# Reordering of the last gate tile's products and the output-weight schedule, moving the branch scaling to ScalarE, and a reduce-based form of the sink maximum

A Trainium2 kernel in raw Bass, reviewed for correctness before it was run.

## The reference

~~~python
import math
import jax, jax.numpy as jnp
from jax import lax
import numpy as np
D_MODEL = 1024
BATCH = 1
SEQ = 1024
DEPTH = 1
HEAD_DIM = 64
SWA_Q_HEADS = 8
SWA_KV_HEADS = 2
SWA_WINDOW = 128
DIL_HEADS = 4
DIL_PAIRS = ((128, 1), (512, 4), (2048, 16))
MEM_HEADS = 4
MEM_LEN = 256
BLOCK = 128
ROPE_THETA = 10000.0
LN_EPS = 1e-5
RMS_EPS = 1e-6
DEEPNORM_ALPHA = (2 * DEPTH) ** 0.25
DEEPNORM_BETA = (8 * DEPTH) ** -0.25
W_A = SWA_Q_HEADS * HEAD_DIM
W_KV_A = SWA_KV_HEADS * HEAD_DIM
W_B = DIL_HEADS * HEAD_DIM
W_C = MEM_HEADS * HEAD_DIM
D_MIX = W_A + W_B + W_C
IN_SPLITS = (W_A, W_KV_A, W_KV_A, W_B, W_B, W_B, W_C, D_MIX)
D_IN = sum(IN_SPLITS)
kernel_name = "hymba_swa_sink_dilated_mem_deepnorm"
def rope_tables(seq_len):
    pos = jnp.arange(seq_len, dtype=jnp.float32)
    inv = ROPE_THETA ** (-jnp.arange(0, HEAD_DIM, 2, dtype=jnp.float32) / HEAD_DIM)
    ang = pos[:, None] * inv[None, :]
    ang = jnp.concatenate([ang, ang], axis=-1)
    return jnp.cos(ang), jnp.sin(ang)
def apply_rope(t, cos, sin):
    tf = t.astype(jnp.float32)
    half = HEAD_DIM // 2
    rot = jnp.concatenate([-tf[..., half:], tf[..., :half]], axis=-1)
    return (tf * cos[None, :, None, :] + rot * sin[None, :, None, :]).astype(t.dtype)
def banded_causal_attention(q, k, v, max_dist, sinks=None):
    N, L, H, D = q.shape
    Hkv = k.shape[2]
    G = H // Hkv
    n_blk = -(-L // BLOCK)
    pad = n_blk * BLOCK - L
    if pad:
        q, k, v = [jnp.pad(t, ((0, 0), (0, pad), (0, 0), (0, 0))) for t in (q, k, v)]
    qb = q.reshape(N, n_blk, BLOCK, Hkv, G, D)
    kb = k.reshape(N, n_blk, BLOCK, Hkv, D)
    vb = v.reshape(N, n_blk, BLOCK, Hkv, D)
    def with_prev(t):
        prev = jnp.pad(t, ((0, 0), (1, 0), (0, 0), (0, 0), (0, 0)))[:, :-1]
        return jnp.concatenate([prev, t], axis=2)
    kk, vv = with_prev(kb), with_prev(vb)
    s = jnp.einsum('nbqhgd,nbkhd->nbhgqk', qb, kk,
                   preferred_element_type=jnp.float32) * (D ** -0.5)
    qi = jnp.arange(BLOCK)[:, None]
    kj = jnp.arange(2 * BLOCK)[None, :]
    dist = qi + BLOCK - kj
    band = (dist >= 0) & (dist <= max_dist)
    blk = jnp.arange(n_blk)[:, None, None]
    mask = band[None] & ((blk > 0) | (kj >= BLOCK)[None])
    s = jnp.where(mask[None, :, None, None], s, -jnp.inf)
    m = s.max(axis=-1)
    if sinks is not None:
        sink = sinks.astype(jnp.float32).reshape(Hkv, G)[None, None, :, :, None]
        m = jnp.maximum(m, sink)
    p = jnp.exp(s - m[..., None])
    denom = p.sum(axis=-1)
    if sinks is not None:
        denom = denom + jnp.exp(sink - m)
    o = jnp.einsum('nbhgqk,nbkhd->nbqhgd', (p / denom[..., None]).astype(v.dtype), vv)
    lse = m + jnp.log(denom)
    o = o.reshape(N, n_blk * BLOCK, H, D)[:, :L]
    lse = lse.transpose(0, 1, 4, 2, 3).reshape(N, n_blk * BLOCK, H)[:, :L]
    return o, lse
def dilated_attention(q, k, v):
    B, S, H, D = q.shape
    outs, lses = [], []
    for window, dil in DIL_PAIRS:
        Ls = S // dil
        def to_stream(t):
            return t.reshape(B, Ls, dil, H, D).transpose(0, 2, 1, 3, 4).reshape(B * dil, Ls, H, D)
        o, lse = banded_causal_attention(to_stream(q), to_stream(k), to_stream(v), window // dil)
        outs.append(o.reshape(B, dil, Ls, H, D).transpose(0, 2, 1, 3, 4).reshape(B, S, H, D))
        lses.append(lse.reshape(B, dil, Ls, H).transpose(0, 2, 1, 3).reshape(B, S, H))
    w = jax.nn.softmax(jnp.stack(lses), axis=0)
    o = jnp.einsum('pbsh,pbshd->bshd', w, jnp.stack(outs).astype(jnp.float32))
    return o.astype(q.dtype)
def memory_attention(q, mk, mv):
    s = jnp.einsum('bshd,bmhd->bhsm', q, mk, preferred_element_type=jnp.float32) * (HEAD_DIM ** -0.5)
    p = jax.nn.softmax(s, axis=-1)
    return jnp.einsum('bhsm,bmhd->bshd', p.astype(mv.dtype), mv)
def rms_normalize(t):
    tf = t.astype(jnp.float32)
    return tf * lax.rsqrt(jnp.mean(tf * tf, axis=-1, keepdims=True) + RMS_EPS)
def layer_norm(t, gain, bias):
    tf = t.astype(jnp.float32)
    mu = jnp.mean(tf, axis=-1, keepdims=True)
    var = jnp.mean(jnp.square(tf - mu), axis=-1, keepdims=True)
    return (tf - mu) * lax.rsqrt(var + LN_EPS) * gain.astype(jnp.float32) + bias.astype(jnp.float32)
def setup_inputs(seed: int = 0) -> dict:
    key = jax.random.key(seed)
    ks = jax.random.split(key, 10)
    x = jax.random.normal(ks[0], (BATCH, SEQ, D_MODEL), jnp.float32)
    mem = jax.random.normal(ks[1], (BATCH, MEM_LEN, D_MODEL), jnp.float32)
    w_in = jax.random.normal(ks[2], (DEPTH, D_MODEL, D_IN), jnp.float32) * D_MODEL ** -0.5
    b_in = 0.02 * jax.random.normal(ks[3], (DEPTH, D_IN), jnp.float32)
    w_mem = jax.random.normal(ks[4], (DEPTH, D_MODEL, 2 * W_C), jnp.float32) * D_MODEL ** -0.5
    attn_sinks = 0.5 * jax.random.normal(ks[5], (DEPTH, SWA_Q_HEADS), jnp.float32)
    g_branch = 1.0 + 0.05 * jax.random.normal(ks[6], (DEPTH, D_MIX), jnp.float32)
    w_out = (jax.random.normal(ks[7], (DEPTH, D_MIX, D_MODEL), jnp.float32)
             * D_MIX ** -0.5 * DEEPNORM_BETA)
    ln_gain = 1.0 + 0.05 * jax.random.normal(ks[8], (DEPTH, D_MODEL), jnp.float32)
    ln_bias = 0.02 * jax.random.normal(ks[9], (DEPTH, D_MODEL), jnp.float32)
    return {"x": x, "mem": mem, "w_in": w_in, "b_in": b_in, "w_mem": w_mem,
            "attn_sinks": attn_sinks, "g_branch": g_branch, "w_out": w_out,
            "ln_gain": ln_gain, "ln_bias": ln_bias}
def reference(x, mem, w_in, b_in, w_mem, attn_sinks, g_branch, w_out, ln_gain, ln_bias):
    B, S, _ = x.shape
    M = mem.shape[1]
    cos, sin = rope_tables(S)
    split_idx = [int(i) for i in np.cumsum(IN_SPLITS)[:-1]]
    def heads(t, n):
        return t.reshape(t.shape[0], t.shape[1], n, HEAD_DIM)
    for l in range(DEPTH):
        h = jnp.einsum('bsd,de->bse', x, w_in[l]) + b_in[l]
        qa, ka, va, qb, kb, vb, qc, z = jnp.split(h, split_idx, axis=-1)
        oa, _ = banded_causal_attention(apply_rope(heads(qa, SWA_Q_HEADS), cos, sin),
                                        apply_rope(heads(ka, SWA_KV_HEADS), cos, sin),
                                        heads(va, SWA_KV_HEADS),
                                        SWA_WINDOW - 1, attn_sinks[l])
        ob = dilated_attention(apply_rope(heads(qb, DIL_HEADS), cos, sin),
                               apply_rope(heads(kb, DIL_HEADS), cos, sin),
                               heads(vb, DIL_HEADS))
        mkv = jnp.einsum('bmd,de->bme', mem, w_mem[l])
        mk, mv = jnp.split(mkv, 2, axis=-1)
        oc = memory_attention(heads(qc, MEM_HEADS), heads(mk, MEM_HEADS), heads(mv, MEM_HEADS))
        y = jnp.concatenate([rms_normalize(oa.reshape(B, S, W_A)),
                             rms_normalize(ob.reshape(B, S, W_B)),
                             rms_normalize(oc.reshape(B, S, W_C))], axis=-1)
        y = y * g_branch[l].astype(jnp.float32) * jax.nn.silu(z.astype(jnp.float32))
        y = jnp.einsum('bse,ed->bsd', y.astype(x.dtype), w_out[l])
        x = layer_norm(DEEPNORM_ALPHA * x + y, ln_gain[l], ln_bias[l]).astype(x.dtype)
    return x
_drawn_inputs = setup_inputs
def setup_inputs(seed=0):
    import zlib
    import numpy as np
    out = dict(_drawn_inputs(seed))
    spreads = {}
    factors = {'attn_sinks': 8.0, 'g_branch': 3.866, 'ln_bias': 2.858}
    for name, (base, spread) in spreads.items():
        noise = np.random.default_rng([zlib.crc32(name.encode()), seed]).standard_normal(out[name].shape)
        drawn = base * np.exp(spread * noise) if base else spread * noise
        out[name] = __import__('jax').numpy.asarray(drawn.astype(out[name].dtype))
    for name, factor in factors.items():
        out[name] = (out[name] * factor).astype(out[name].dtype)
    return out
~~~

## The kernel before

This version passed the check below.

Parts that the change does not touch are left out, as marked.

~~~python
from contextlib import ExitStack
import numpy as np
import concourse.bass as bass
from concourse import mybir
F32 = mybir.dt.float32
F32R = mybir.dt.float32r
ALU = mybir.AluOpType
ACT = mybir.ActivationFunctionType
AX = mybir.AxisListType
P = 128
SEQ = 1024
DM = 1024
MEM = 256
NB = SEQ // P
NBM = MEM // P
KT = DM // P
HD = 64
HA, GA = 8, 2
HB = 4
HC = 4
WINDOW = 128
PAIRS = ((128, 1), (512, 4), (2048, 16))
DEPTH = 1
ALPHA = float((2 * DEPTH) ** 0.25)
RMS_EPS = 1e-6
LN_EPS = 1e-5
SCALE = HD ** -0.5
MASKED = -1e30
C = 256
HALF = 512
VW = HD + 2
POOL_COLS = 320
W_A, W_KV, W_B, W_C = HA * HD, GA * HD, HB * HD, HC * HD
COL_QA, COL_KA, COL_VA = 0, W_A, W_A + W_KV
COL_QB = COL_VA + W_KV
COL_KB, COL_VB = COL_QB + W_B, COL_QB + 2 * W_B
COL_QC = COL_VB + W_B
COL_Z = COL_QC + W_C
QKV = COL_Z
FT = (W_A + W_B + W_C) // P
GROUP = 4
TURNED = ("mk", "qc", "kb", "q")
# ... lines 43 to 58 left out
UNITS = units()
UB = len(UNITS) // NB
CLASSES, CP = 4, P // 4
FAR = {4: 3, 5: 4, 6: 4, 7: 6}
QO = 6
GATE_ITERATIONS = 2
FIRST_PIECES = ((0, 1), (1, 2), (2, 4), (4, 8))
PREPARED = {3: (4, (5, 6, 6, 7)), 4: (8, (9, 9, 10, 10)), 5: (11, (11, 11, 12, 12)), 6: (13, (13, 13, 14, 14)),
            7: (18, (18, 19, 19, 20)), 8: (22, (22, 23, 23, 24)), "g0": (26, (27, 27)), "g1": (27, (28, 28))}
QS = 4
QUERIES_AT = 28
GATES = 2 * FT
LAST_TILE_AT = 2 * GATE_ITERATIONS * (FT - 1)
WO_AT = [LAST_TILE_AT + at for at in (1, 2, 2, 3, 3, 4, 6, 8)]
BRANCHES = ((0, W_A), (W_A, W_B), (W_A + W_B, W_C))
BRANCH_TILES = [list(range(lo // P, (lo + n) // P)) for lo, n in BRANCHES]
OUT_ITERATIONS = (7, 7, 7, 7, 8, 9, 5, 4)
OUT_AT = [LAST_TILE_AT + 5]
for i in range(1, NB):
    OUT_AT.append(max(OUT_AT[-1] + OUT_ITERATIONS[i - 1], UB * (i + 1) + (6 if i < NB - 1 else 1)))
def branch_done(i, j):
    return max(u for u, unit in enumerate(UNITS) if unit[0] == "abc"[j] and unit[1] == i) + 4
RMS_AT = {(i, j): max(OUT_AT[i] - 6 + j, branch_done(i, j)) for i in range(1, NB - 1) for j in range(3)}
RMS_AT.update({(0, j): OUT_AT[0] - before for j, before in enumerate((7, 4, 0))})
RMS_AT.update({(NB - 1, j): branch_done(NB - 1, j) for j in range(3)})
SCALE_AT = {key: v if key[0] == NB - 1 else v + 1 for key, v in RMS_AT.items()}
Y_AT = {key: v + 1 for key, v in SCALE_AT.items()}
YSPLIT_AT = {key: v if key[0] == NB - 1 else v + 2 for key, v in Y_AT.items()}
BY_BRANCH = (0, NB - 1)
RES_AT = [{i: OUT_AT[i] + (n if i in BY_BRANCH else -(-n // 2)) - 1 for i, n in enumerate(OUT_ITERATIONS)},
          {i: OUT_AT[i] + n for i, n in enumerate(OUT_ITERATIONS)}]
STATS_AT = RES_AT[1]
NORM_AT = {i: v + 1 for i, v in RES_AT[1].items()}
NORM_AT[NB - 2] = YSPLIT_AT[NB - 1, 2]
for table in (RMS_AT, SCALE_AT, Y_AT, YSPLIT_AT, NORM_AT):
    assert [table[key] for key in sorted(table)] == sorted(table.values())
ITERATIONS = max(NORM_AT.values()) + 1
def halves_at(v):
    n, step = divmod(v, GATE_ITERATIONS)
    if v in (LAST_TILE_AT + 3, LAST_TILE_AT + 4):
        return [v - LAST_TILE_AT - 3 + GATES - 2]
    return [n] if step == GATE_ITERATIONS - 1 and 0 <= n < GATES - 2 else []
FAR_VALUES_AT = 6
GATE_LOAD_AT = [4 * f - 4 for f in range(FT)]
WO_LOAD_AT = [LAST_TILE_AT + k // 2 for k in range(FT)]
def stage_at(v, table):
    return [key for key, at in sorted(table.items()) if at == v]
def wo_tiles(v):
    return [k for k in range(FT) if WO_AT[k] == v]
def out_order(i):
    halves_of = [[0, 1]] if i in BY_BRANCH else [[0], [1]]
# ... lines 110 to 190 left out
def layer(nc, x, x_t, mem_t, w_qkv, w_gate, w_mem, b_in, sinks, g_branch, w_out, ln_gain, ln_bias,
# ... lines 192 to 196 left out
    with ExitStack() as ctx:
        def sem(name):
            return ctx.enter_context(nc.semaphore(name))
# ... lines 200 to 221 left out
        rope_parts, keys_rotated = sem("rope_parts"), sem("keys_rotated")
        turn_parts, turn_rotated = sem("turn_parts"), sem("turn_rotated")
        turn_rounded, turn_split = sem("turn_rounded"), sem("turn_split")
        keys_rounded, negated, gate_exp = sem("keys_rounded"), sem("negated"), sem("gate_exp")
        gate_logged, gate_sigmoid, gate_done = sem("gate_logged"), sem("gate_sigmoid"), sem("gate_done")
        row_max, picked, far_merged = sem("row_max"), sem("picked"), sem("far_merged")
        neg_max, sink_gap_ready, sink_exp_ready = sem("neg_max"), sem("sink_gap_ready"), sem("sink_exp_ready")
        probs_ready, pv_done, den_sum = sem("probs_ready"), sem("pv_done"), sem("den_sum")
        den_rcp, o_done, ones_set = sem("den_rcp"), sem("o_done"), sem("ones_set")
        squares, rms_logged, rms_ready = sem("squares"), sem("rms_logged"), sem("rms_ready")
        o_scaled, y_rounded, y_split = sem("o_scaled"), sem("y_rounded"), sem("y_split")
        wo_rounded, wo_split = sem("wo_rounded"), sem("wo_split")
        res_sum, ln_part, ln_stats = sem("res_sum"), sem("ln_part"), sem("ln_stats")
# ... lines 235 to 312 left out
        ident = at("ident", [P, P], F32, Region(nbytes(P)).base)
        def small(name, *shape):
            return at(name, [P, *shape], F32, Region(-(-nbytes(*shape) // 32) * 32).base)
        turn_bias = small("turn_bias", 5, 2)
        z_bias, neg_z_bias = small("z_bias", FT), small("neg_z_bias", FT)
        g_col = small("g_col", FT)
        sink_row, neg_sink = small("sink_row", HA), small("neg_sink", HA)
        mx = small("mx", 2, 2)
        nb = small("nb", 4, 2)
        gap, gap_exp = small("gap", 4, 2), small("gap_exp", 4, 2)
        den_all, rden = small("den_all", 4, 2), small("rden", 4, 2)
        sq = small("sq", 2, 3)
        rms_log, rms = small("rms_log", 2, 3), small("rms", 2, 3)
# ... lines 326 to 329 left out
        wide = [ctx.enter_context(nc.psum_tensor(f"wide{b}", [P, HALF], F32)) for b in range(3)]
        narrow = [ctx.enter_context(nc.psum_tensor(f"narrow{b}", [P, HALF], F32)) for b in range(2)]
        long_ps = [ctx.enter_context(nc.psum_tensor(f"long_ps{b}", [P, HALF], F32)) for b in range(2)]
        o_ps = ctx.enter_context(nc.psum_tensor("o_ps", [P, HALF], F32))
        first_ps = [long_ps[0], long_ps[1], o_ps, narrow[1]]
        def f32(ap):
            return ap.bitcast(F32)
        def bank_of(ring, turns, key):
            n = turns[key]
            return n, ring[n % len(ring)]
# ... lines 340 to 343 left out
        def key_dst(k):
            c, i = jobs[plan.key_jobs[k]]
            return k_a[:, :, i * P:(i + 1) * P], GA
        def v_tile(u, t, hh):
            kind, _, h0, _, _ = UNITS[u]
            h = h0 + hh
# ... lines 350 to 352 left out
            return (v_b if kind == "b" else v_c)[:, t, h, :]
        def q_cols(u, hh):
            kind, _, h0, _, _ = UNITS[u]
            return {"a": 0, "b": W_A, "c": W_A + W_B}[kind] + (h0 + hh) * HD
# ... lines 357 to 383 left out
        def _(sp):
# ... lines 385 to 416 left out
            with nc.allow_non_contiguous_dma(reason="one value per partition"):
                sp.dma_start(z_bias[:, :], b_in[0, COL_Z:].rearrange("(f p) -> p f", p=P))\
                  .then_inc(gate_cols_in, 16)
                sp.dma_start(g_col[:, :], g_branch[0].rearrange("(f p) -> p f", p=P))\
                  .then_inc(gate_cols_in, 16)
            sp.dma_start(sink_row[:, :], sinks[0].partition_broadcast(P)).then_inc(sinks_in, 16)
            sp.dma_start(mask_a[:, :], mask_a_d).then_inc(mask_a_in, 16)
            sp.dma_start(pick[:, :], pick_d).then_inc(mask_a_in, 16)
# ... lines 425 to 436 left out
            def load_turned_keys(n):
                c, i = jobs[n]
                sp.wait_ge(*spills(n))
                for half in range(2):
                    for piece in range(2):
# ... lines 442 to 445 left out
                        else:
                            row = piece * HD + half * HD // 2
                            dst = k_b[row:row + HD // 2, :, i * C:(i + 1) * C]
                            src = kb_spill[i, half, :, cols].rearrange("(h d) t -> d h t", d=HD // 2)
                        sp.dma_start(f32(dst), src).then_inc(turned_keys_in, 16)
            def store_values():
                sp.wait_ge(first_read, 4)
# ... lines 453 to 497 left out
            def load_wo(k):
                if k < FT - 1:
                    sp.wait_ge(x_used, k + 1)
                else:
                    sp.wait_ge(gate_full, GATES)
                sp.dma_start(wo_raw[:, k, :], w_out[0, k * P:(k + 1) * P, :]).then_inc(wo_in[k], 16)
            def load_residual(i):
# ... lines 505 to 518 left out
            for v in range(ITERATIONS + 3):
# ... lines 520 to 529 left out
                if v == WO_LOAD_AT[FT - 1]:
                    sp.dma_start(gain[:, :], ln_gain[0].partition_broadcast(P)).then_inc(ln_in, 16)
                    sp.dma_start(bias[:, :], ln_bias[0].partition_broadcast(P)).then_inc(ln_in, 16)
                    load_residual(0)
                    load_residual(1)
# ... lines 535 to 542 left out
        def _(pe):
            def first_chunk():
                s = slot_of(0)
                for k in range(KT):
# ... lines 547 to 550 left out
                    for i in range(NB):
# ... lines 552 to 562 left out
                        if k == KT - 1 and i % 2:
                            mm.then_inc(first_full, 1)
            def project(n):
                c, i = jobs[n]
# ... lines 567 to 573 left out
                if kinds[c][0] in TURNED:
                    cols = slice(i * C, (i + 1) * C)
                    for half in range(2):
                        dst, f = bank[:, half * C:(half + 1) * C], slice(half * P, (half + 1) * P)
                        for k in range(KT):
# ... lines 579 to 584 left out
                            mm = pe.matmul(dst, w_lo[s][:, k, f], t_hi[:, k, cols], start=False, stop=(k == KT - 1))
                    mm.then_inc(wide_full, 1)
                    return
                cols = slice(i * P, (i + 1) * P)
                for h in range(2):
                    pe.wait_ge(chunk_rounded, 2 * (c - 1) + h + 1)
                    pe.wait_ge(chunk_split, 4 * (c - 1) + 2 * (h + 1))
                    for k in range(h * KT // 2, (h + 1) * KT // 2):
# ... lines 593 to 595 left out
                        mm = pe.matmul(dst, t_lo[:, k, cols], w_hi[s][:, k, :], start=False, stop=(k == KT - 1))
                mm.then_inc(wide_full, 1)
            def transpose_keys(k):
                _, heads = key_dst(k)
# ... lines 600 to 612 left out
                {"job": project, "keys": transpose_keys}[what](n)
            def wait_gate_split(f):
                if f < 2:
                    pe.wait_ge(first_gates_split, 2 * (f + 1))
                else:
                    pe.wait_ge(gate_split, f - 1)
            def last_gate_products(k):
                f = FT - 1
                if k == 0:
                    pe.wait_ge(gate_rounded, f + 1)
                    wait_gate_split(f)
                for h in range(2):
                    if k == 0:
                        pe.wait_ge(gate_done, 2 * f + h - 1)
                    cols = slice(h * HALF, (h + 1) * HALF)
                    dst = long_ps[h][:, :]
                    pe.matmul(dst, g_hi[f % 2][:, k, :], x_hi[:, k, cols], start=(k == 0), stop=False)
                    pe.matmul(dst, g_hi[f % 2][:, k, :], x_lo[:, k, cols], start=False, stop=False)
                    mm = pe.matmul(dst, g_lo[f % 2][:, k, :], x_hi[:, k, cols], start=False, stop=(k == KT - 1))
                    if k == KT - 1:
                        mm.then_inc(gate_full, 1)
                if k < KT - 1:
                    mm.then_inc(x_used, 1)
            def gate_products(v, part):
                n, step = divmod(v, GATE_ITERATIONS)
                f, h = divmod(n, 2)
                shares = 2 * GATE_ITERATIONS
                share = 2 * step + part
                if f == FT - 1:
                    last_gate_products(shares * h + share)
                    return
                if share == 0:
                    pe.wait_ge(gate_rounded, f + 1)
                    wait_gate_split(f)
                    if n >= 2:
                        pe.wait_ge(gate_done, n - 1)
# ... lines 649 to 654 left out
                if share == shares - 1:
                    mm.then_inc(gate_full, 1)
            def score(u):
                kind, i, h0, heads, nk = UNITS[u]
# ... lines 659 to 667 left out
                for c, (lo, hi) in enumerate(key_chunks(u)):
                    _, bank = bank_of(wide, plan.wide, ("scores", u, c))
                    for hh in range(heads):
# ... lines 671 to 679 left out
                        mm = pe.matmul(dst, q[:, hh, P:2 * P], keys, start=False, stop=True)
                    mm.then_inc(wide_full, 1)
            def transpose_probs(u):
                pe.wait_ge(probs_ready, u + 1)
# ... lines 684 to 691 left out
            def times_v(u):
# ... lines 693 to 711 left out
                for g, (_, n) in enumerate(groups):
                    w, h = plan.pt[u, 0] % 4, UNITS[u][2]
                    at_col = (UNITS[u][4] - far_tiles(u) + g) * P
                    for c in range(CLASSES):
                        rows = slice(c * CP, (c + 1) * CP)
                        mm = pe.matmul(o_ps[rows, 0:VW], prob_t[w][0:n * CP, at_col + c * CP:at_col + (c + 1) * CP],
                                       v_far[0:n * CP, g, c, h, :], start=False, stop=(g == len(groups) - 1),
                                       tile_position=(0, c * CP))
                mm.then_inc(pv_done, 1)
            def transpose_y(i, j):
                pe.wait_ge(o_scaled, 3 * i + j + 1)
                n, bank = bank_of(narrow, plan.narrow, ("y", i, j))
                pe.wait_ge(narrow_read[n % 2], n // 2)
                for c, f in enumerate(BRANCH_TILES[j]):
                    t = pe.transpose(bank[:, c * P:(c + 1) * P], qo[:, i % QO, f * P:(f + 1) * P], ident[:, :])
                t.then_inc(narrow_full, 1)
            def out_products(i, v, part):
                order = out_order(i)
                quarters = 4 * OUT_ITERATIONS[i]
# ... lines 731 to 733 left out
                for n in range(first * len(order) // quarters, end * len(order) // quarters):
# ... lines 735 to 740 left out
                    if p == 0 and k == 0 and i == 0:
                        pe.wait_ge(gate_done, GATES - 1 + half)
                    if p == 0 and k == 0 and i > 0:
                        pe.wait_ge(res_sum, 2 * i + half - 1)
                    y = y_lo[:, k, i * P:(i + 1) * P] if p == 2 else y_hi[:, i % QO, k, :]
                    w = wo_lo if p == 1 else wo_hi
                    mm = pe.matmul(long_ps[half][:, :], y, w[:, k, half * HALF:(half + 1) * HALF],
                                   start=(k == 0 and p == 0), stop=(n == half_done[half]))
                    if n == half_done[half]:
                        mm.then_inc(out_full, 1)
            def filler(v, part):
                if v < GATE_ITERATIONS * GATES:
                    gate_products(v, part)
                for i in range(NB):
                    if OUT_AT[i] <= v < OUT_AT[i] + OUT_ITERATIONS[i]:
                        out_products(i, v, part)
            filler(0, 0)
            for v in range(ITERATIONS):
# ... lines 759 to 770 left out
        def _(act):
# ... lines 772 to 775 left out
            def chunk_hi(c):
                s = slot_of(c)
                for h in range(2):
                    act.wait_ge(chunk_in[s][h], 16 * (c // 3 + 1 if c % 3 else c // 3))
                    k = slice(h * KT // 2, (h + 1) * KT // 2)
                    act.activation(w_hi[s][:, k, :], w_raw[s][:, k, :], ACT.Copy).then_inc(chunk_rounded, 1)
            def first_hi(m):
                s = slot_of(0)
                k = slice(*FIRST_PIECES[m])
                act.wait_ge(first_in[m], 16)
                act.activation(w_hi[s][:, k, :], w_raw[s][:, k, :], ACT.Copy).then_inc(first_rounded, 1)
            def x_hi_half(k, h):
                cols = slice(h * HALF, (h + 1) * HALF)
                act.wait_ge(x_in[k][h], 16)
                act.activation(x_hi[:, k, cols], x_raw[:, k, cols], ACT.Copy).then_inc(x_rounded, 1)
            def memory_hi():
                act.wait_ge(mem_in, 16)
                for h in range(2):
                    k = slice(h * KT // 2, (h + 1) * KT // 2)
                    act.activation(mem_hi[:, k, :], mem_raw[:, k, :], ACT.Copy).then_inc(mem_rounded, 1)
            def keys_hi(k):
                dst, heads = key_dst(k)
# ... lines 798 to 818 left out
            def gate_hi(f):
                act.wait_ge(gate_in[f % 2], 16 * (f // 2 + 1))
                act.activation(g_hi[f % 2][:, :, :], g_raw[f % 2][:, :, :], ACT.Copy).then_inc(gate_rounded, 1)
            for k in range(KT):
                for m, (lo, _) in enumerate(FIRST_PIECES):
# ... lines 824 to 841 left out
            def half_sigmoid(n):
# ... lines 843 to 847 left out
                   .then_inc(gate_exp, 1)
                act.wait_ge(gate_exp, n + 1)
                act.activation(e, e, ACT.Ln, bias=1.0).then_inc(gate_logged, 1)
                act.wait_ge(gate_logged, n + 1)
                act.activation(e, e, ACT.Exp, scale=-1.0).then_inc(gate_sigmoid, 1)
            def unit_exp(u):
                kind, _, _, heads, nk = UNITS[u]
                s, r = u % 2, u % 4
                act.wait_ge(neg_max, u + 1)
                from_bank = kind == "c" or two_tiles(u)
                if from_bank:
                    _, bank = bank_of(wide, plan.wide, ("scores", u, 0))
                    if u >= 2:
# ... lines 861 to 865 left out
                for hh in range(heads):
                    cols = slice(hh * P, (hh + 1) * P) if kind == "a" else slice(hh * C, hh * C + nk * P)
                    if far_tiles(u):
                        cols = slice(HALF - (nk - far_tiles(u)) * P, HALF + far_tiles(u) * CP)
                    src = prob[s][:, cols]
                    if from_bank:
                        src = bank[:, hh * C + P:(hh + 1) * C] if kind == "a" else bank[:, cols]
                    e = act.activation(prob[s][:, cols], src, ACT.Exp, bias=nb[:, r, hh:hh + 1])
                e.then_inc(probs_ready, 1)
                if kind == "a":
                    act.wait_ge(sink_gap_ready, a_index[u] + 1)
                    act.activation(gap_exp[:, r, :], gap[:, r, :], ACT.Exp).then_inc(sink_exp_ready, 1)
            def unit_pt(u):
                if two_tiles(u):
                    return
                for c, w in plan.pt_chunks(u):
# ... lines 882 to 885 left out
                    size = P * len(turn_tiles(u)[4 * c:4 * c + 4])
                    act.activation(prob_t[w % 4][:, 0:size], bank[:, 0:size], ACT.Copy).then_inc(narrow_read[n % 2], 1)
            def branch_rms(i, j):
                lo, n = BRANCHES[j]
# ... lines 890 to 892 left out
                act.wait_ge(squares, 3 * i + j + 1)
                act.activation(rms_log[:, i % 2, j:j + 1], sq[:, i % 2, j:j + 1], ACT.Ln, bias=RMS_EPS)\
                   .then_inc(rms_logged, 1)
                act.wait_ge(rms_logged, 3 * i + j + 1)
                act.activation(rms[:, i % 2, j:j + 1], rms_log[:, i % 2, j:j + 1], ACT.Exp, scale=-0.5)\
                   .then_inc(rms_ready, 1)
            act.wait_ge(negated, 2)
            act.wait_ge(turn_split, len(plan.turned))
            act.wait_ge(*spills(plan.turned[-2]))
            for v in range(ITERATIONS):
                for k in wo_tiles(v):
                    act.wait_ge(wo_in[k], 16)
                    act.activation(wo_hi[:, k, :], wo_raw[:, k, :], ACT.Copy, scale=g_col[:, k:k + 1])\
# ... lines 906 to 915 left out
                for i in stage_at(v, NORM_AT):
# ... lines 917 to 919 left out
                    act.activation(res[s][:, cols], res[s][:, cols], ACT.Identity, bias=ln_shift[:, s:s + 1],
                                   scale=ln_rstd[:, s:s + 1]).then_inc(normed, 1)
                for i, j in stage_at(v, RMS_AT):
                    branch_rms(i, j)
                for i, j in stage_at(v, YSPLIT_AT):
                    n = plan.narrow["y", i, j]
                    act.wait_ge(narrow_read[n % 2], n // 2 + 1)
                    f = slice(BRANCH_TILES[j][0], BRANCH_TILES[j][-1] + 1)
                    act.activation(y_hi[:, i % QO, f, :], zt[:, f, i * P:(i + 1) * P], ACT.Copy).then_inc(y_rounded, 1)
                for i in stage_at(v, STATS_AT):
                    s = i % 2
                    act.wait_ge(ln_stats, i + 1)
                    act.activation(ln_log[:, s:s + 1], moments[:, s, 1:2], ACT.Ln, bias=LN_EPS).then_inc(ln_logged, 1)
                    act.wait_ge(ln_logged, i + 1)
                    act.activation(ln_rstd[:, s:s + 1], ln_log[:, s:s + 1], ACT.Exp, scale=-0.5)\
                       .then_inc(ln_rstd_ready, 1)
        @block.vector
        def _(dve):
# ... lines 938 to 963 left out
            def finish_first():
                b = heads_view(b_row[:, C:2 * C], HB).unsqueeze(1).to_broadcast([P, 2, HB, HD])
                dve.wait_ge(bias_in, 32)
                for j in range(4):
                    dve.wait_ge(first_full, j + 1)
                    dve.tensor_tensor(v_b[:, 2 * j:2 * j + 2, :, 0:HD],
                                      first_ps[j][:, :].rearrange("p (i h d) -> p i h d", i=2, h=HB),
                                      b, ALU.add).then_inc(first_read, 1)
            def keys_lo(k):
                dst, heads = key_dst(k)
                dve.wait_ge(keys_rounded, k + 1)
                n, bank = bank_of(narrow, plan.narrow, ("keys", k))
                dve.tensor_tensor(dst[HD:P], bank[HD:P, 0:heads * P].rearrange("p (h t) -> p h t", h=heads),
                                  f32(dst[HD:P]), ALU.subtract).then_inc(narrow_read[n % 2], 1)
            def finish_job(n):
                c, i = jobs[n]
# ... lines 980 to 988 left out
            def finish_turned(n, bank):
# ... lines 990 to 1005 left out
                cos, sin = cos_t[:, i * C:(i + 1) * C], sin_t[:, i * C:(i + 1) * C]
                def rotate_part(to, bank_half, bias, table):
                    if kinds[c][3] != 2:
                        return dve.scalar_tensor_tensor(turn[:, to, :], bank_half, bias, table, ALU.add, ALU.mult)
# ... lines 1010 to 1022 left out
                dve.wait_ge(h_read, n + 1)
                dve.tensor_tensor(turn[:, 1, :], turn[:, 1, :], turn[:, 3, :], ALU.add).then_inc(turn_rotated, 1)
            def turned_lo(n):
                c, _ = jobs[n]
# ... lines 1027 to 1035 left out
                else:
                    dve.scalar_tensor_tensor(split[:, 1], turn[:, 0:2, :].rearrange("p a (b t) -> p a b t", b=2), SCALE,
                                             f32(split[:, 0]), ALU.mult, ALU.subtract).then_inc(turn_split, 1)
            def finish_keys(n, bank):
                _, i = jobs[n]
# ... lines 1041 to 1046 left out
                dve.tensor_tensor(v_a[:, i, :, 0:HD], heads_view(bank[:, W_KV:C], GA), heads_view(b[:, W_KV:C], GA),
                                  ALU.add)
                dve.tensor_tensor(h_sb[:, :], bank[:, 0:W_KV], b[:, 0:W_KV], ALU.add).then_inc(h_read, 1)
                dve.wait_ge(h_read, n + 1)
                h3 = heads_view(h_sb[:, :], GA)
                r3, s3 = heads_view(rot_cos[:, :], GA), heads_view(rot_sin[:, :], GA)
                tab = rope[:, i, :]
                def per_head(lo, hi):
                    return tab[:, lo:hi].unsqueeze(1).to_broadcast([P, GA, hi - lo])
                half = HD // 2
# ... lines 1057 to 1062 left out
                dve.tensor_tensor(keys2[k % 2][:, :, :, :], r3.unsqueeze(2).to_broadcast(shape),
                                  s3.unsqueeze(2).to_broadcast(shape), ALU.add).then_inc(keys_rotated, 1)
            for k in range(KT):
                for m, (lo, _) in enumerate(FIRST_PIECES):
# ... lines 1067 to 1084 left out
                            chunk_lo(item, q)
                    if n in plan.turned:
                        turned_lo(n)
            dve.wait_ge(gate_cols_in, 32)
            dve.wait_ge(sinks_in, 16)
            dve.tensor_scalar(neg_z_bias[:, :], z_bias[:, :], -1.0, None, ALU.mult).then_inc(negated, 1)
            dve.tensor_scalar(neg_sink[:, :], sink_row[:, :], -1.0, None, ALU.mult).then_inc(negated, 1)
            def half_silu(n):
                f, h = divmod(n, 2)
                dve.wait_ge(gate_sigmoid, n + 1)
                dve.scalar_tensor_tensor(zt[:, f, h * HALF:(h + 1) * HALF], long_ps[n % 2][:, :], z_bias[:, f:f + 1],
                                         gate_e[n % 2][:, :], ALU.add, ALU.mult).then_inc(gate_done, 1)
            def sink_max(u):
                s, r, h0 = u % 2, u % 4, UNITS[u][2]
                ns = neg_sink[:, h0:h0 + 2]
                dve.scalar_tensor_tensor(nb[:, r, :], mx[:, s, :], -1.0, ns, ALU.mult, ALU.min)\
                   .then_inc(neg_max, 1)
                dve.wait_ge(neg_max, u + 1)
                dve.tensor_tensor(gap[:, r, :], nb[:, r, :], ns, ALU.subtract).then_inc(sink_gap_ready, 1)
            def unit_sides(u):
                w = plan.pt[u, 0]
                dve.wait_ge(narrow_full, plan.narrow["probs", u, 0] + 1)
                n, bank = bank_of(narrow, plan.narrow, ("probs", u, 0))
                if w >= 4:
                    dve.wait_ge(pv_done, plan.pt_unit[w - 4] + 1)
# ... lines 1110 to 1114 left out
            def unit_max(u):
# ... lines 1116 to 1119 left out
                if kind == "c":
                    dve.wait_ge(wide_full, plan.wide["scores", u, 0] + 1)
                    _, bank = bank_of(wide, plan.wide, ("scores", u, 0))
                    dve.tensor_reduce(nb[:, r, :], heads_view(bank[:, 0:2 * C], 2), AX.X, ALU.max, negate=True)\
                       .then_inc(neg_max, 1)
                    return
                if two_tiles(u):
                    dve.wait_ge(wide_full, plan.wide["scores", u, 0] + 1)
                    _, bank = bank_of(wide, plan.wide, ("scores", u, 0))
                    older, newer = [bank[:, 0:2 * C].rearrange("p (h t k) -> p h t k", h=2, t=2)[:, :, t, :]
                                    for t in range(2)]
                    dve.copy_predicated(newer, pick[:, :].unsqueeze(1).to_broadcast([P, 2, P]), older)\
                       .then_inc(picked, 1)
                    dve.wait_ge(picked, two_index[u] + 1)
                    dve.tensor_reduce(mx[:, s, :], newer, AX.X, ALU.max).then_inc(row_max, 1)
                    dve.wait_ge(row_max, masked_index[u] + 1)
                    sink_max(u)
                    return
                if u >= 2:
                    dve.wait_ge(narrow_full, probs_turn(u - 2) + 1)
                if masked_index[u] == 0:
# ... lines 1141 to 1143 left out
                for c, (lo, hi) in enumerate(key_chunks(u)):
# ... lines 1145 to 1154 left out
                    else:
                        for hh in range(heads):
                            ttr = dve.tensor_tensor_reduce(prob[s][:, hh * P:(hh + 1) * P],
                                                           bank[:, hh * C:hh * C + P], mask_a[:, :], 1.0, -3e38,
                                                           ALU.add, ALU.max, mx[:, s, hh:hh + 1])
                ttr.then_inc(row_max, 1)
                dve.wait_ge(row_max, masked_index[u] + 1)
                if kind == "b":
                    dve.tensor_reduce(nb[:, r, 0:1], mx[:, s, 0:len(key_chunks(u))], AX.X, ALU.max, negate=True)\
                       .then_inc(neg_max, 1)
                    done = merges(u) - len(far_groups(u))
                    for g, (first, n) in enumerate(far_groups(u)):
                        if g:
                            dve.wait_ge(far_merged, done + g)
                        at_col = HALF if g == 0 else 0
                        dve.tensor_reduce(prob[s][:, HALF + g * P:HALF + g * P + n * CP],
                                          prob[s][:, at_col:at_col + n * P].rearrange("p (j c) -> p j c", c=CLASSES),
                                          AX.X, ALU.max).then_inc(far_merged, 1)
                else:
                    sink_max(u)
            def unit_out(u):
                kind, i, _, heads, _ = UNITS[u]
                r = u % 4
                if i >= QO and u == i * UB:
                    dve.wait_ge(out_full, 2 * (i - QO) + 2)
                o_u = o_ps[:, 0:heads * VW].rearrange("p (h d) -> p h d", h=heads)
                dve.wait_ge(pv_done, u + 1)
                total = o_u[:, :, HD]
                if kind == "a":
                    dve.wait_ge(sink_exp_ready, a_index[u] + 1)
                    dve.tensor_tensor(den_all[:, r, :], total, gap_exp[:, r, :], ALU.add).then_inc(den_sum, 1)
                    dve.wait_ge(den_sum, a_index[u] + 1)
                    total = den_all[:, r, 0:heads]
                dve.reciprocal(rden[:, r, 0:heads], total).then_inc(den_rcp, 1)
                dve.wait_ge(den_rcp, u + 1)
                col = q_cols(u, 0)
                dve.tensor_tensor(heads_view(qo[:, i % QO, col:col + heads * HD], heads), o_u[:, :, 0:HD],
                                  rden[:, r, 0:heads].unsqueeze(2).to_broadcast([P, heads, HD]), ALU.mult)\
                   .then_inc(o_done, 1)
            dve.wait_ge(negated, 2)
            dve.wait_ge(mask_a_in, 48)
            for v in range(ITERATIONS):
                if 0 <= v - 4 < n_units:
                    unit_out(v - 4)
                if 0 <= v - 1 < n_units:
                    unit_max(v - 1)
# ... lines 1201 to 1204 left out
                for i, j in stage_at(v, Y_AT):
# ... lines 1206 to 1210 left out
                    if j == 1:
                        z = z.rearrange("p f (m c) -> p f m c", c=CLASSES)
                        y = y.rearrange("p f (c m) -> p f m c", c=CLASSES)
                    dve.tensor_tensor(z, y, z, ALU.mult).then_inc(narrow_read[n % 2], 1)
                for i in stage_at(v, NORM_AT):
                    s = i % 2
                    dve.wait_ge(ln_rstd_ready, i + 1)
                    dve.scalar_tensor_tensor(ln_shift[:, s:s + 1], moments[:, s, 0:1], -1.0, ln_rstd[:, s:s + 1],
                                             ALU.mult, ALU.mult).then_inc(ln_shift_ready, 1)
                    if i == NB - 1:
                        cols = slice(POOL_COLS, DM)
                        dve.wait_ge(ln_in, 32)
                        dve.scalar_tensor_tensor(res[s][:, cols], res[s][:, cols], moments[:, s, 0:1], gain[:, cols],
                                                 ALU.subtract, ALU.mult).then_inc(centred, 1)
                        dve.wait_ge(centred, 1)
                        dve.scalar_tensor_tensor(res[s][:, cols], res[s][:, cols], ln_rstd[:, s:s + 1], bias[:, cols],
                                                 ALU.mult, ALU.add).then_inc(finished_dve, 1)
                for half in range(2):
                    for i in stage_at(v, RES_AT[half]):
# ... lines 1230 to 1232 left out
                        dve.scalar_tensor_tensor(res[i % 2][:, cols], res[i % 2][:, cols], ALPHA, long_ps[half][:, :],
                                                 ALU.mult, ALU.add).then_inc(res_sum, 1)
                        dve.wait_ge(res_sum, 2 * i + half + 1)
                        dve.bn_stats(stats[:, i % 2, half, :], res[i % 2][:, cols]).then_inc(ln_part, 1)
                for k in wo_tiles(v):
                    dve.wait_ge(wo_rounded, k + 1)
                    dve.scalar_tensor_tensor(wo_lo[:, k, :], wo_raw[:, k, :], g_col[:, k:k + 1], f32(wo_hi[:, k, :]),
                                             ALU.mult, ALU.subtract).then_inc(wo_split, 1)
                for i, j in stage_at(v, SCALE_AT):
                    lo, n = BRANCHES[j]
                    dve.wait_ge(rms_ready, 3 * i + j + 1)
                    dve.tensor_scalar(qo[:, i % QO, lo:lo + n], qo[:, i % QO, lo:lo + n], rms[:, i % 2, j:j + 1], None,
                                      ALU.mult).then_inc(o_scaled, 1)
                for i in stage_at(v, STATS_AT):
                    dve.wait_ge(ln_part, 2 * i + 2)
                    dve.bn_aggr(moments[:, i % 2, :], stats[:, i % 2, :, :]).then_inc(ln_stats, 1)
        @block.gpsimd
        def _(pool):
            def gate_lo(f):
                pool.wait_ge(gate_rounded, f + 1)
                pool.tensor_tensor(g_lo[f % 2][:, :, :], g_raw[f % 2][:, :, :], f32(g_hi[f % 2][:, :, :]),
                                   ALU.subtract).then_inc(gate_split, 1)
            for v in (v_a, v_b, v_c):
                pool.memset(v[:, :, :, HD:VW], 1.0).then_inc(ones_set, 1)
            for v in range(ITERATIONS):
# ... lines 1258 to 1262 left out
                for i in stage_at(v, NORM_AT):
# ... lines 1264 to 1267 left out
                    pool.wait_ge(normed, i + 1)
                    pool.tensor_tensor(res[s][:, cols], res[s][:, cols], gain[:, cols], ALU.mult).then_inc(gained, 1)
                    pool.wait_ge(gained, i + 1)
                    pool.tensor_tensor(res[s][:, cols], res[s][:, cols], bias[:, cols], ALU.add).then_inc(finished, 1)
                f, since = divmod(v, 2 * GATE_ITERATIONS)
                if since == GATE_ITERATIONS and 1 <= f < FT - 1:
# ... lines 1274 to 1280 left out
def turned_tables():
    table = rope_table()
    return [np.ascontiguousarray(np.tile(table[:, lo:lo + HD // 2].T, (GROUP, 1))) for lo in (0, HD + HD // 2)]
# ... lines 1284 to 1299 left out
def kernel(**inputs):
# ... lines 1301 to 1321 left out
    args = [nc.dram_tensor(name, a.shape, mybir.dt.from_np(a.dtype), kind="ExternalInput").ap()
            for name, a in arrays.items()]
    out = nc.dram_tensor("out", (1, SEQ, DM), F32, kind="ExternalOutput").ap()
    q_spill = nc.dram_tensor("q_spill", (NB, 4, 2, P, 2 * P), F32, kind="Internal").ap()
    kb_spill = nc.dram_tensor("kb_spill", (SEQ // C, 2, P, 2 * C), F32, kind="Internal").ap()
    mk_spill = nc.dram_tensor("mk_spill", (2, P, 2 * MEM), F32, kind="Internal").ap()
    v_spill = nc.dram_tensor("v_spill", (SEQ, HB * VW), F32, kind="Internal").ap()
# ... lines 1329 to 1332 left out
~~~

## The change

The last gate tile no longer advances both halves of the sequence together. Half 0 runs ahead so its sigmoid can start earlier, half 1 releases the x tiles, and the output-weight loads and splits follow that order. The RMS scaling of each branch moves from VectorE to ScalarE, straight after the factor is computed. The sink maximum and the sink gap become small `tensor_reduce` calls over two interleaved tables, `lows` (minus maximum, minus sink) and `shifts` (exp bias, sink).

~~~diff
--- before.py
+++ after.py
@@ -68,9 +68,11 @@
 QS = 4
 QUERIES_AT = 28
 GATES = 2 * FT
 LAST_TILE_AT = 2 * GATE_ITERATIONS * (FT - 1)
-WO_AT = [LAST_TILE_AT + at for at in (1, 2, 2, 3, 3, 4, 6, 8)]
+WO_AT = [LAST_TILE_AT + at for at in (2, 3, 3, 4, 5, 6, 7, 8)]
+LAST_TILE = [((0, 0), (0, 1)), ((0, 2), (1, 0)), ((1, 1), (0, 3)), ((1, 2),), ((0, 4), (1, 3)), ((0, 5),),
+             ((0, 6), (0, 7)), ((1, 4),), ((1, 5), (1, 6)), ((1, 7),)]
 BRANCHES = ((0, W_A), (W_A, W_B), (W_A + W_B, W_C))
 BRANCH_TILES = [list(range(lo // P, (lo + n) // P)) for lo, n in BRANCHES]
 OUT_ITERATIONS = (7, 7, 7, 7, 8, 9, 5, 4)
 OUT_AT = [LAST_TILE_AT + 5]
@@ -80,18 +82,17 @@
     return max(u for u, unit in enumerate(UNITS) if unit[0] == "abc"[j] and unit[1] == i) + 4
 RMS_AT = {(i, j): max(OUT_AT[i] - 6 + j, branch_done(i, j)) for i in range(1, NB - 1) for j in range(3)}
 RMS_AT.update({(0, j): OUT_AT[0] - before for j, before in enumerate((7, 4, 0))})
 RMS_AT.update({(NB - 1, j): branch_done(NB - 1, j) for j in range(3)})
-SCALE_AT = {key: v if key[0] == NB - 1 else v + 1 for key, v in RMS_AT.items()}
-Y_AT = {key: v + 1 for key, v in SCALE_AT.items()}
+Y_AT = {key: v + (1 if key[0] == NB - 1 else 2) for key, v in RMS_AT.items()}
 YSPLIT_AT = {key: v if key[0] == NB - 1 else v + 2 for key, v in Y_AT.items()}
 BY_BRANCH = (0, NB - 1)
 RES_AT = [{i: OUT_AT[i] + (n if i in BY_BRANCH else -(-n // 2)) - 1 for i, n in enumerate(OUT_ITERATIONS)},
           {i: OUT_AT[i] + n for i, n in enumerate(OUT_ITERATIONS)}]
 STATS_AT = RES_AT[1]
 NORM_AT = {i: v + 1 for i, v in RES_AT[1].items()}
 NORM_AT[NB - 2] = YSPLIT_AT[NB - 1, 2]
-for table in (RMS_AT, SCALE_AT, Y_AT, YSPLIT_AT, NORM_AT):
+for table in (RMS_AT, Y_AT, YSPLIT_AT, NORM_AT):
     assert [table[key] for key in sorted(table)] == sorted(table.values())
 ITERATIONS = max(NORM_AT.values()) + 1
 def halves_at(v):
     n, step = divmod(v, GATE_ITERATIONS)
@@ -99,9 +100,9 @@
         return [v - LAST_TILE_AT - 3 + GATES - 2]
     return [n] if step == GATE_ITERATIONS - 1 and 0 <= n < GATES - 2 else []
 FAR_VALUES_AT = 6
 GATE_LOAD_AT = [4 * f - 4 for f in range(FT)]
-WO_LOAD_AT = [LAST_TILE_AT + k // 2 for k in range(FT)]
+WO_LOAD_AT = [LAST_TILE_AT + part // 2 for k in range(FT) for part, made in enumerate(LAST_TILE) if (1, k) in made]
 def stage_at(v, table):
     return [key for key, at in sorted(table.items()) if at == v]
 def wo_tiles(v):
     return [k for k in range(FT) if WO_AT[k] == v]
@@ -224,8 +225,9 @@
         turn_rounded, turn_split = sem("turn_rounded"), sem("turn_split")
         keys_rounded, negated, gate_exp = sem("keys_rounded"), sem("negated"), sem("gate_exp")
         gate_logged, gate_sigmoid, gate_done = sem("gate_logged"), sem("gate_sigmoid"), sem("gate_done")
         row_max, picked, far_merged = sem("row_max"), sem("picked"), sem("far_merged")
+        first_lows = sem("first_lows")
         neg_max, sink_gap_ready, sink_exp_ready = sem("neg_max"), sem("sink_gap_ready"), sem("sink_exp_ready")
         probs_ready, pv_done, den_sum = sem("probs_ready"), sem("pv_done"), sem("den_sum")
         den_rcp, o_done, ones_set = sem("den_rcp"), sem("o_done"), sem("ones_set")
         squares, rms_logged, rms_ready = sem("squares"), sem("rms_logged"), sem("rms_ready")
@@ -315,9 +317,10 @@
             return at(name, [P, *shape], F32, Region(-(-nbytes(*shape) // 32) * 32).base)
         turn_bias = small("turn_bias", 5, 2)
         z_bias, neg_z_bias = small("z_bias", FT), small("neg_z_bias", FT)
         g_col = small("g_col", FT)
-        sink_row, neg_sink = small("sink_row", HA), small("neg_sink", HA)
+        sink_row = small("sink_row", HA)
+        lows, shifts = small("lows", HA // 2, 2, 2), small("shifts", HA // 2, 2, 2)
         mx = small("mx", 2, 2)
         nb = small("nb", 4, 2)
         gap, gap_exp = small("gap", 4, 2), small("gap_exp", 4, 2)
         den_all, rden = small("den_all", 4, 2), small("rden", 4, 2)
@@ -615,14 +618,14 @@
                 if f < 2:
                     pe.wait_ge(first_gates_split, 2 * (f + 1))
                 else:
                     pe.wait_ge(gate_split, f - 1)
-            def last_gate_products(k):
+            def last_gate_products(part):
                 f = FT - 1
-                if k == 0:
+                if part == 0:
                     pe.wait_ge(gate_rounded, f + 1)
                     wait_gate_split(f)
-                for h in range(2):
+                for h, k in LAST_TILE[part]:
                     if k == 0:
                         pe.wait_ge(gate_done, 2 * f + h - 1)
                     cols = slice(h * HALF, (h + 1) * HALF)
                     dst = long_ps[h][:, :]
@@ -630,17 +633,17 @@
                     pe.matmul(dst, g_hi[f % 2][:, k, :], x_lo[:, k, cols], start=False, stop=False)
                     mm = pe.matmul(dst, g_lo[f % 2][:, k, :], x_hi[:, k, cols], start=False, stop=(k == KT - 1))
                     if k == KT - 1:
                         mm.then_inc(gate_full, 1)
-                if k < KT - 1:
-                    mm.then_inc(x_used, 1)
+                    elif h:
+                        mm.then_inc(x_used, 1)
             def gate_products(v, part):
                 n, step = divmod(v, GATE_ITERATIONS)
                 f, h = divmod(n, 2)
                 shares = 2 * GATE_ITERATIONS
                 share = 2 * step + part
-                if f == FT - 1:
-                    last_gate_products(shares * h + share)
+                if v >= LAST_TILE_AT:
+                    last_gate_products(2 * (v - LAST_TILE_AT) + part)
                     return
                 if share == 0:
                     pe.wait_ge(gate_rounded, f + 1)
                     wait_gate_split(f)
@@ -748,9 +751,9 @@
                                    start=(k == 0 and p == 0), stop=(n == half_done[half]))
                     if n == half_done[half]:
                         mm.then_inc(out_full, 1)
             def filler(v, part):
-                if v < GATE_ITERATIONS * GATES:
+                if v < LAST_TILE_AT + len(LAST_TILE) // 2:
                     gate_products(v, part)
                 for i in range(NB):
                     if OUT_AT[i] <= v < OUT_AT[i] + OUT_ITERATIONS[i]:
                         out_products(i, v, part)
@@ -850,9 +853,9 @@
                 act.activation(e, e, ACT.Ln, bias=1.0).then_inc(gate_logged, 1)
                 act.wait_ge(gate_logged, n + 1)
                 act.activation(e, e, ACT.Exp, scale=-1.0).then_inc(gate_sigmoid, 1)
             def unit_exp(u):
-                kind, _, _, heads, nk = UNITS[u]
+                kind, _, h0, heads, nk = UNITS[u]
                 s, r = u % 2, u % 4
                 act.wait_ge(neg_max, u + 1)
                 from_bank = kind == "c" or two_tiles(u)
                 if from_bank:
@@ -869,9 +872,10 @@
                         cols = slice(HALF - (nk - far_tiles(u)) * P, HALF + far_tiles(u) * CP)
                     src = prob[s][:, cols]
                     if from_bank:
                         src = bank[:, hh * C + P:(hh + 1) * C] if kind == "a" else bank[:, cols]
-                    e = act.activation(prob[s][:, cols], src, ACT.Exp, bias=nb[:, r, hh:hh + 1])
+                    shift = shifts[:, h0 // 2, hh, 0:1] if kind == "a" else nb[:, r, hh:hh + 1]
+                    e = act.activation(prob[s][:, cols], src, ACT.Exp, bias=shift)
                 e.then_inc(probs_ready, 1)
                 if kind == "a":
                     act.wait_ge(sink_gap_ready, a_index[u] + 1)
                     act.activation(gap_exp[:, r, :], gap[:, r, :], ACT.Exp).then_inc(sink_exp_ready, 1)
@@ -895,8 +899,11 @@
                    .then_inc(rms_logged, 1)
                 act.wait_ge(rms_logged, 3 * i + j + 1)
                 act.activation(rms[:, i % 2, j:j + 1], rms_log[:, i % 2, j:j + 1], ACT.Exp, scale=-0.5)\
                    .then_inc(rms_ready, 1)
+                act.wait_ge(rms_ready, 3 * i + j + 1)
+                act.activation(qo[:, i % QO, lo:lo + n], qo[:, i % QO, lo:lo + n], ACT.Copy,
+                               scale=rms[:, i % 2, j:j + 1]).then_inc(o_scaled, 1)
             act.wait_ge(negated, 2)
             act.wait_ge(turn_split, len(plan.turned))
             act.wait_ge(*spills(plan.turned[-2]))
             for v in range(ITERATIONS):
@@ -1087,21 +1094,21 @@
                         turned_lo(n)
             dve.wait_ge(gate_cols_in, 32)
             dve.wait_ge(sinks_in, 16)
             dve.tensor_scalar(neg_z_bias[:, :], z_bias[:, :], -1.0, None, ALU.mult).then_inc(negated, 1)
-            dve.tensor_scalar(neg_sink[:, :], sink_row[:, :], -1.0, None, ALU.mult).then_inc(negated, 1)
+            pairs = sink_row[:, :].rearrange("p (j h) -> p j h", h=2)
+            dve.tensor_scalar(lows[:, :, :, 1], pairs, -1.0, None, ALU.mult).then_inc(negated, 1)
+            dve.tensor_copy(shifts[:, :, :, 1], pairs).then_inc(negated, 1)
             def half_silu(n):
                 f, h = divmod(n, 2)
                 dve.wait_ge(gate_sigmoid, n + 1)
                 dve.scalar_tensor_tensor(zt[:, f, h * HALF:(h + 1) * HALF], long_ps[n % 2][:, :], z_bias[:, f:f + 1],
                                          gate_e[n % 2][:, :], ALU.add, ALU.mult).then_inc(gate_done, 1)
             def sink_max(u):
-                s, r, h0 = u % 2, u % 4, UNITS[u][2]
-                ns = neg_sink[:, h0:h0 + 2]
-                dve.scalar_tensor_tensor(nb[:, r, :], mx[:, s, :], -1.0, ns, ALU.mult, ALU.min)\
-                   .then_inc(neg_max, 1)
+                r, j = u % 4, UNITS[u][2] // 2
+                dve.tensor_reduce(shifts[:, j, :, 0], lows[:, j, :, :], AX.X, ALU.min).then_inc(neg_max, 1)
                 dve.wait_ge(neg_max, u + 1)
-                dve.tensor_tensor(gap[:, r, :], nb[:, r, :], ns, ALU.subtract).then_inc(sink_gap_ready, 1)
+                dve.tensor_reduce(gap[:, r, :], shifts[:, j, :, :], AX.X, ALU.add).then_inc(sink_gap_ready, 1)
             def unit_sides(u):
                 w = plan.pt[u, 0]
                 dve.wait_ge(narrow_full, plan.narrow["probs", u, 0] + 1)
                 n, bank = bank_of(narrow, plan.narrow, ("probs", u, 0))
@@ -1130,9 +1137,9 @@
                                     for t in range(2)]
                     dve.copy_predicated(newer, pick[:, :].unsqueeze(1).to_broadcast([P, 2, P]), older)\
                        .then_inc(picked, 1)
                     dve.wait_ge(picked, two_index[u] + 1)
-                    dve.tensor_reduce(mx[:, s, :], newer, AX.X, ALU.max).then_inc(row_max, 1)
+                    dve.tensor_reduce(lows[:, h0 // 2, :, 0], newer, AX.X, ALU.max, negate=True).then_inc(row_max, 1)
                     dve.wait_ge(row_max, masked_index[u] + 1)
                     sink_max(u)
                     return
                 if u >= 2:
@@ -1170,8 +1177,11 @@
                         dve.tensor_reduce(prob[s][:, HALF + g * P:HALF + g * P + n * CP],
                                           prob[s][:, at_col:at_col + n * P].rearrange("p (j c) -> p j c", c=CLASSES),
                                           AX.X, ALU.max).then_inc(far_merged, 1)
                 else:
+                    dve.tensor_reduce(lows[:, h0 // 2, :, 0], mx[:, s, :].unsqueeze(2), AX.X, ALU.max, negate=True)\
+                       .then_inc(first_lows, 1)
+                    dve.wait_ge(first_lows, a_index[u] + 1)
                     sink_max(u)
             def unit_out(u):
                 kind, i, _, heads, _ = UNITS[u]
                 r = u % 4
@@ -1190,9 +1200,9 @@
                 col = q_cols(u, 0)
                 dve.tensor_tensor(heads_view(qo[:, i % QO, col:col + heads * HD], heads), o_u[:, :, 0:HD],
                                   rden[:, r, 0:heads].unsqueeze(2).to_broadcast([P, heads, HD]), ALU.mult)\
                    .then_inc(o_done, 1)
-            dve.wait_ge(negated, 2)
+            dve.wait_ge(negated, 3)
             dve.wait_ge(mask_a_in, 48)
             for v in range(ITERATIONS):
                 if 0 <= v - 4 < n_units:
                     unit_out(v - 4)
@@ -1237,13 +1247,8 @@
                 for k in wo_tiles(v):
                     dve.wait_ge(wo_rounded, k + 1)
                     dve.scalar_tensor_tensor(wo_lo[:, k, :], wo_raw[:, k, :], g_col[:, k:k + 1], f32(wo_hi[:, k, :]),
                                              ALU.mult, ALU.subtract).then_inc(wo_split, 1)
-                for i, j in stage_at(v, SCALE_AT):
-                    lo, n = BRANCHES[j]
-                    dve.wait_ge(rms_ready, 3 * i + j + 1)
-                    dve.tensor_scalar(qo[:, i % QO, lo:lo + n], qo[:, i % QO, lo:lo + n], rms[:, i % 2, j:j + 1], None,
-                                      ALU.mult).then_inc(o_scaled, 1)
                 for i in stage_at(v, STATS_AT):
                     dve.wait_ge(ln_part, 2 * i + 2)
                     dve.bn_aggr(moments[:, i % 2, :], stats[:, i % 2, :, :]).then_inc(ln_stats, 1)
         @block.gpsimd
~~~

## The check

The check is the build for the chip, then a run in the instruction-level simulator with its race detector on. The run must end, and the outputs must be finite and agree with the reference within bounds. The ways it can end:

A. it passes
B. a data race: two accesses to the same memory (SBUF, PSUM or DRAM) that nothing orders, a PSUM bank conflict among them
C. a semaphore race: a wait that different increments can meet, or an increment or clear that is not ordered with a wait and can change what the wait sees
D. deadlock or hang: instructions wait on each other for ever, whether the build finds the cycle, the simulator stops, or the run times out
E. NaN or inf turns up in an output or on the way
F. wrong values: finite, but they differ from the reference by more than the check allows
G. a read of memory that was never written or still holds another tile's data, or an access out of bounds
H. the build refuses the kernel: no space, an operand or instruction that the hardware rules do not allow, or a check of the builder such as low-precision accumulation
I. the chip stops the program with an error

## The review, before the run

**Last gate tile.**
- The ten parts of `LAST_TILE` hold all sixteen `(h, k)` pairs once. Each half's k runs 0 to 7, so `start=(k == 0)` and `stop` fall correctly. The halves accumulate in separate banks, `long_ps[0]` and `long_ps[1]`.
- The `gate_done` waits are 13 for h=0 and 14 for h=1, which are the previous tenants of the two banks (halves 12 and 13).
- `gate_full` rises for (0,7) in part 6 and for (1,7) in part 9, so count 15 still means half 14 and count 16 means half 15.
- The guard is now `v < 28 + 5`. Part 9 therefore runs at v=32, just before `OUT_AT[0] = 33`.

**Release of x.**
- `elif h: mm.then_inc(x_used, 1)` fires for (1,0) to (1,6). That is seven increments against waits of 1 to 7, and `load_wo(7)` waits for `gate_full` 16.
- For every k, (0,k) is issued before (1,k). The closest case is k=0, in parts 0 and 1. `x_used >= k+1` still covers every reader of rows up to k.

**Hang.**
- `WO_LOAD_AT` becomes 28, 29, 29, 30, 31, 32, 32, 32. Each entry is the iteration of the part it waits for, the same relation as before.
- ScalarE takes the tiles at 30, 31, 31, 32, 33, 34, 35, 36, at least two iterations after each release.
- Half 15 is handled at v=32 and now needs `filler(32, 1)`. Ordinary halves already had this relation: half 13 at v=27 needs `filler(27, 1)`.
- This is the first such case at an even v. The PE loop order and the SP loop are only partly shown, so some doubt stays here.

**Scaling on ScalarE.**
- The in-place Copy follows waits on `squares` and `rms_ready`, so the Square read and the factor are both complete.
- PE still waits on `o_scaled`, `3 * i + j + 1`. One engine increments it, in the order asserted for `RMS_AT`.
- Reuse of the `qo` slot by block i+6 waits on `out_full`. PE reaches that only after transposes that waited for `o_scaled`, so ScalarE's write is ordered before VectorE's next one.
- `rms[:, i % 2, j]` is rewritten two blocks later, after a `YSPLIT` wait that depends on the same chain.
- `Y_AT` has the same values as before. `Copy` with a per-partition scale is already used for `wo_hi`.

**Sink arithmetic.**
- min(-mx, -sink) equals -max(mx, sink), the old `nb`. Adding the sink gives sink - m, the old gap. Everything is fp32.
- The constant columns are written before the loop. VectorE waits `negated` 3. ScalarE's wait of 2 is enough, because it reads only `neg_z_bias` and column 0 of `shifts`, the latter after `neg_max`.
- `shifts[:, j]` and `lows[:, j]` are reused one block later, mostly about ten units on. Where they are ten units apart, `unit_out(u)` has by then waited for `pv_done`, which follows `probs_ready`, and for `sink_exp_ready`. There both the exp read and the gap read are finished.
- `first_lows` rises only for `a` units that are not two-tile. Those are the four of block 0, with `a_index` 0 to 3, against waits of 1 to 4.
- `mx[:, s, :].unsqueeze(2)` is [P,2,1] and reduces to [P,2]. Both `mx` columns are written by the two `tensor_tensor_reduce` calls.
- `row_max` is still raised once per masked unit.

**Space.** `neg_sink` (32 bytes) gives way to two 64-byte tables, 96 bytes more per partition, plus one semaphore. The full memory map is not shown, so a refusal for space cannot be excluded.

**Names.** `unit_max` now uses `h0`, and its unpacking line is not shown. `unit_exp` had its unpacking amended for the same need, which suggests that `h0` was already bound in `unit_max`.

The least trusted place is half 15 at v=32, with SP, PE, ScalarE and VectorE all meeting on `filler(32, 1)`. Nothing shown closes a cycle there.

Chances: A 85%, B 4%, C 1%, D 4%, E 0.5%, F 2%, G 0.5%, H 2.5%, I 0.5%.

Forecast: A

## The result

The version passed the check. It also gave the right result on a Trainium2 chip.

## Which parts matter

Each of these was run through the same check:

- the change without its part at lines 619 to 642 (from `def last_gate_products(k):`) of the kernel before: deadlocked ("DeadlockException: Deadlock detected! / simulate(): machine quiescent with 12 timeline(s) still parked — deadlock: /   core 0 I-3367: parked on SemWait { wait: SyncWait { sync_type: semaphore, id: 177, ant_name: Some("gate_rounded"), wait_mode: sem_ge_imm, wait_value: Some(9), wait_reg: None }, receive_overhead_ns: 12 }")

## Why

**The extra iteration of the last gate tile.** `LAST_TILE` has ten parts and starts at `LAST_TILE_AT` = 28. Its last part runs at v=32, and the guard `if v < LAST_TILE_AT + len(LAST_TILE) // 2:` lets that through. The new dispatch `if v >= LAST_TILE_AT:` sends v=32 to `last_gate_products(2 * (v - LAST_TILE_AT) + part)`, parts 8 and 9.

The run with lines 619 to 642 left as before shows that the dispatch and the guard must change together. The old function takes k from 0 to 7 and finishes at v=31. The new guard still calls `gate_products` at v=32. There `divmod(32, 2)` gives n=16 and `divmod(16, 2)` gives f=8, so `if f == FT - 1:` fails, because `FT` is 8. With part 0 the share is 0, and PE reaches `pe.wait_ge(gate_rounded, f + 1)` with value 9.

The only code shown that raises `gate_rounded` is `gate_hi(f)`, one increment per call. Its calls are not printed, but there are `FT` = 8 tiles and `GATE_LOAD_AT` has eight entries, so no ninth increment is expected. On that reading this is a count that can never be met, not a cycle. It matches the message: `gate_rounded`, `wait_value: Some(9)`.

**Releasing x.** `elif h: mm.then_inc(x_used, 1)` fires on (1,0) to (1,6), seven times, against the loader's waits of 1 to 7 for k from 0 to 6. For every k, (0,k) stands before (1,k) in the list, so count k+1 covers both readers of row k. Swapping a pair would release a row that half 0 still has to read (not run). `load_wo(7)` waits for `gate_full` 16, which only (1,7) completes.

**The two accumulation banks.** Half 0 waits for `gate_done` 13 and half 1 for 14, the previous tenants of `long_ps[0]` and `long_ps[1]`. Each half's k runs 0 to 7, so `start` and `stop` fall on the first and last product of its bank. (0,7) is issued in part 6 and (1,7) in part 9, so `gate_full` 15 still belongs to half 14.

**Scaling on ScalarE.** `act.wait_ge(rms_ready, 3 * i + j + 1)` stands between writing `rms` and using it as `scale`. The Trainium skill, "VectorE: DVE Perf Modes", reports a ScalarE accumulator output read stale as the next op's scale when no semaphore lies between. Omitting the wait would risk that (not run). `Y_AT` keeps its old values: one after the factor for the last block, two otherwise.

**Sink tables.** min(-max, -sink) is the old `nb`, and adding sink gives the old gap. `dve.wait_ge(negated, 3)` covers the third setup write, `shifts[:, :, :, 1]`. A wait of 2 would leave that copy unordered with the first gap reduce by this semaphore (not run). For the `a` units that are not two-tile, `first_lows` orders the negated maximum before the minimum reduce; for the two-tile units `row_max` does.

Unless the pair returns sooner, its `shifts` slot is rewritten only after `unit_out`, which runs three units behind `unit_max`. It has waited for `pv_done` and `sink_exp_ready`, so the earlier readers are done as long as the pair does not return within three units.

**Not settled.** The unit order, the full memory map and most of the PE and SP loops are not printed. For these the passing run is the evidence. Only one part was removed, so the need for the other changes is argued from code.

## On a chip

A simulator pass leaves open what silicon does with real timing. Here the version also gave the right result on a Trainium2 chip, which closes this for the values of that run. A rare ordering fault that one run does not hit stays open.

## The review in hindsight

The forecast was right. The deciding steps were the enumeration of `LAST_TILE` (all sixteen pairs, (0,k) before (1,k)) and the matching counts of `x_used`, `gate_full` and `gate_done`.

There is a real gap. "The guard is now `v < 28 + 5`. Part 9 therefore runs at v=32" does not follow from the guard alone. It also needs `if v >= LAST_TILE_AT:`, which the review does not mention. Working `divmod` at v=32 gives f=8, which the old test `if f == FT - 1:` would have missed, sending PE to a wait for a ninth `gate_rounded`. That is the deadlock of the run with the part left out.

The review did name v=32 as the least trusted place, but for half 15 meeting `filler(32, 1)`. The shown deadlock, with the part left out, arises one call earlier, in part 0, on another semaphore.

## What to carry to other kernels

When a schedule is stretched by an iteration, evaluate every index derived from the loop counter at the new last value, including the tests that choose between the special and the ordinary path. A guard that admits one more trip and a dispatch still written for the old range can send the engine to a wait whose count no producer reaches. When products are reordered, list every (half, k) pair and check that the increment which frees a buffer follows its last reader.
